# A change to a kernel

A Trainium2 kernel in raw Bass. Each change is traced through the code before it is run; then its result is given, and at the end why.

## The inputs

From the reference program:

~~~python
D_MODEL = 1024
BATCH = 1
SEQ = 512
DEPTH = 4
N_MIXERS = 3
N_A = (DEPTH + 2) // 3
N_B = (DEPTH + 1) // 3
N_C = DEPTH // 3
RMS_EPS = 1e-6
LN_EPS = 1e-5
ROPE_THETA = 10000.0
D_FF = -(-8 * D_MODEL // (3 * 256)) * 256
GM_CHUNK = 128
GM_WIDTH = 2 * D_MODEL
GM_GROUPS = 8
NSA_HEADS = 16
NSA_KV_GROUPS = 4
NSA_HPG = NSA_HEADS // NSA_KV_GROUPS
NSA_HEAD_DIM = D_MODEL // NSA_HEADS
NSA_KV = NSA_KV_GROUPS * NSA_HEAD_DIM
CMP_LEN = 32
CMP_STRIDE = 16
CMP_HIDDEN = 4 * NSA_HEAD_DIM
SEL_LEN = 64
N_SELECT = 8
WIN = 512
NSA_Q_BLOCK = 64
NSA_IN = NSA_HEADS * NSA_HEAD_DIM + 6 * NSA_KV + 3 * NSA_HEADS
RET_HEADS = 4
RET_QK_DIM = D_MODEL // RET_HEADS
RET_V_DIM = 2 * RET_QK_DIM
RET_CHUNK = 128
RET_IN = 2 * RET_HEADS * RET_QK_DIM + 2 * RET_HEADS * RET_V_DIM
kernel_name = "hybrid_gmlp_nsa_retention_trunk"
_drawn_inputs = setup_inputs
def setup_inputs(seed: int = 0) -> dict:
    key = jax.random.key(seed)
    ks = jax.random.split(key, 24)
    f32 = jnp.float32
    def dense(k, shape, fan_in):
        return jax.random.normal(k, shape, f32) * (fan_in ** -0.5)
    def gain(k, shape):
        return 1.0 + 0.05 * jax.random.normal(k, shape, f32)
    x = jax.random.normal(ks[0], (BATCH, SEQ, D_MODEL), f32)
    offs = jax.random.randint(ks[1], (BATCH, 1), 0, 4096, dtype=jnp.int32)
    positions = (offs + jnp.arange(SEQ, dtype=jnp.int32)[None, :]).astype(jnp.int32)
    return {
        "x": x,
        "positions": positions,
        "norm_g": gain(ks[2], (DEPTH, 4, D_MODEL)),
        "ffn_w_gate": dense(ks[3], (DEPTH, D_MODEL, D_FF), D_MODEL),
        "ffn_w_up": dense(ks[4], (DEPTH, D_MODEL, D_FF), D_MODEL),
        "ffn_w_down": dense(ks[5], (DEPTH, D_FF, D_MODEL), D_FF),
        "gm_w_in": dense(ks[6], (N_A, D_MODEL, 2 * GM_WIDTH), D_MODEL),
        "gm_ln_g": gain(ks[7], (N_A, GM_WIDTH)),
        "gm_ln_b": 0.02 * jax.random.normal(ks[8], (N_A, GM_WIDTH), f32),
        "gm_w_s": dense(ks[9], (N_A, GM_GROUPS, GM_CHUNK, GM_CHUNK), GM_CHUNK),
        "gm_b_s": 1.0 + 0.1 * jax.random.normal(ks[10], (N_A, GM_GROUPS, GM_CHUNK), f32),
        "gm_w_out": dense(ks[11], (N_A, GM_WIDTH, D_MODEL), GM_WIDTH),
        "nsa_w_in": dense(ks[12], (N_B, D_MODEL, NSA_IN), D_MODEL),
        "nsa_cmp_pe": 0.1 * jax.random.normal(ks[13], (N_B, 2, CMP_LEN, NSA_HEAD_DIM), f32),
        "nsa_cmp_w1": dense(ks[14], (N_B, 2, CMP_LEN * NSA_HEAD_DIM, CMP_HIDDEN), CMP_LEN * NSA_HEAD_DIM),
        "nsa_cmp_w2": dense(ks[15], (N_B, 2, CMP_HIDDEN, NSA_HEAD_DIM), CMP_HIDDEN),
        "nsa_w_out": dense(ks[16], (N_B, NSA_HEADS * NSA_HEAD_DIM, D_MODEL), NSA_HEADS * NSA_HEAD_DIM),
        "ret_w_in": dense(ks[17], (N_C, D_MODEL, RET_IN), D_MODEL),
        "ret_gn_g": gain(ks[18], (N_C, RET_HEADS * RET_V_DIM)),
        "ret_w_out": dense(ks[19], (N_C, RET_HEADS * RET_V_DIM, D_MODEL), RET_HEADS * RET_V_DIM),
    }
def setup_inputs(seed=0):
    import zlib
    import numpy as np
    out = dict(_drawn_inputs(seed))
    spreads = {}
    factors = {'gm_ln_b': 4.012}
    for name, (base, spread) in spreads.items():
        noise = np.random.default_rng([zlib.crc32(name.encode()), seed]).standard_normal(out[name].shape)
        drawn = base * np.exp(spread * noise) if base else spread * noise
        out[name] = __import__('jax').numpy.asarray(drawn.astype(out[name].dtype))
    for name, factor in factors.items():
        out[name] = (out[name] * factor).astype(out[name].dtype)
    return out
~~~

## The kernel

This version passes the check below. Parts that the changes do not touch are left out, as marked.

~~~python
from contextlib import ExitStack
import numpy as np
import concourse.bass as bass
from concourse import mybir
P = 128
SEQ = 512
D_MODEL = 1024
DT = D_MODEL // P
CH = SEQ // P
D_FF = 2816
FT = D_FF // P
KMAX = 8
SLOTS = 4
AHEAD = 3
BANKS = 4
HALF = SEQ // 2
ENTRY = 3
# ... lines 18 to 26 left out
H_NSA = 16
G_NSA = 4
HD = 64
# ... lines 30 to 34 left out
MASKED = -1e30
# ... lines 36 to 43 left out
AX = mybir.AxisListType
# ... lines 45 to 50 left out
    a = 6.28125
    b = float(np.round((2 * np.pi - a) * 2 ** 20) / 2 ** 20)
    return a, b, float(np.float32(2 * np.pi - a - b))
TWO_PI = _two_pi()
NSA_UNITS = ([(m * P, "q") for m in range(8)] + [(1024 + m * P, "kc") for m in range(2)] + [(1280 + m * P, "vc") for m in range(2)]
# ... lines 56 to 62 stand in the diff
VALUES = ("vs", "vw", "gate")
def loop(eng, iters, step, peel_first=0, peel_last=0):
    for i in range(peel_first):
        step(i)
    middle = iters - peel_first - peel_last
# ... lines 68 to 72 left out
def half(hf):
    return slice(HALF * hf, HALF * hf + HALF)
# ... lines 75 to 78 left out
def wait(eng, sem, value):
    if not isinstance(value, int) or value > 0:
        eng.wait_ge(sem, value)
# ... lines 82 to 86 left out
        kind = layer % 3
# ... lines 88 to 106 left out
def build(nc, x, positions, norm_g, ffn_w_gate, ffn_w_up, ffn_w_down,
# ... lines 108 to 112 left out
    with ctx:
        at = [(nc.sbuf_base + 63) // 64 * 64]
        def place(name, shape, dt=f32, offset=None):
            size = int(np.prod(shape[1:])) * 4
            if offset is None:
                offset = at[0]
                at[0] += size
            return nc.alloc_sbuf_tensor_at(name, shape, dt, offset=offset)
# ... lines 121 to 128 left out
        B = at[0]
        at[0] += 2 * FT * SEQ * 4
        work = place("work", [P, 6, SEQ])
# ... lines 132 to 136 left out
        ident = place("ident", [P, P])
# ... lines 138 to 147 left out
        KB = 1024
# ... lines 149 to 173 left out
        rp = [place(f"rp{m}", [P, SEQ - m * P], f32, B + 76 * KB + sum(SEQ - k * P for k in range(m)) * 4) for m in range(CH)]
# ... lines 175 to 182 left out
        nq = place("nq", [P, 8, SEQ], f32, B)
        kd = place("kd", [P, 2, G_NSA, SEQ], f32, B + 16 * KB)
        o_hi = place("o_hi", [P, DT, SEQ], f32r, B)
        o_lo = place("o_lo", [P, DT, SEQ], f32r, B + 16 * KB)
        vt = place("vt", [P, 2, CH, 2 * P], f32, B + 32 * KB)
        kc2 = place("kc2", [P, 2, G_NSA, SEQ], f32, B + 40 * KB)
        gt = place("gt", [P, CH, P], f32, B + 56 * KB)
        n_cos = place("n_cos", [P, SEQ], f32, B + 58 * KB)
        n_sin = place("n_sin", [P, SEQ], f32, B + 60 * KB)
# ... lines 192 to 198 stand in the diff
        w2 = place("w2", [P, 2, 2, P], f32, B + 69 * KB)
        perm = place("perm", [P, P], f32, B + 71 * KB)
        h1k = place("h1k", [P, 2, G_NSA, 32], f32, B + 72 * KB)
        h1v = place("h1v", [P, 2, G_NSA, P], f32, B + 75 * KB)
        stg = place("stg", [P, 2, G_NSA, 32], f32, B + 74 * KB)
# ... lines 204 to 212 stand in the diff
        otok = place("otok", [P, CH, D_MODEL], f32, off_a)
        def psum(name, n):
            return ctx.enter_context(nc.psum_tensor(name, [P, n, SEQ], f32))
        acc = psum("acc", BANKS)
        tr = psum("tr", 2)
        st = psum("st", 2)
# ... lines 219 to 268 left out
            return PL[b // 2]
        def step_of(b, hf, t):
            return 2 * DT * b + DT * hf + t + 1
        def squares_of(t):
# ... lines 273 to 280 stand in the diff
            def load(n, slot, src, kt):
                wait(sp, lo_done, n - SLOTS + 1)
                sp.dma_start(w_raw[:, slot, 0:kt, :], src.rearrange("(k p) m -> p k m", p=P)).then_inc(loaded[slot], 16)
            def stream(n0, iters, U, src, kts, peel_first=0):
# ... lines 285 to 288 left out
            def cols(w, r0, r1, c):
# ... lines 290 to 296 left out
            for L in PL:
                l, z = L["layer"], L["z"]
                first = 1 if L["n_in"] == 0 else 0
                if L["kind"] == 0:
                    for j in range(16):
                        n, grp, kq = L["n_in"] + j, j // 4, j % 4
                        wait(sp, lo_done, n - SLOTS + 1)
# ... lines 304 to 315 left out
                if L["kind"] == 1:
                    for u, (c0, _) in enumerate(NSA_UNITS):
                        load(L["n_in"] + u, (L["n_in"] + u) % SLOTS, nsa_w_in[z, :, c0:c0 + P], DT)
                        if u == ENTRY + 1:
                            sp.wait_ge(a_lo_done, 2 * DT * (L["b_in"] + 1))
                            sp.dma_start(perm[:, :], c_perm).then_inc(n_tab_in, 16)
                            sp.dma_start(causal[:, :], c_causal).then_inc(n_tab_in, 16)
                            sp.dma_start(cmp_bias[:, :, :], c_cmp_bias).then_inc(n_tab_in, 16)
                            sp.dma_start(cmp_keep[:, :, :], c_cmp_keep).then_inc(n_tab_in, 16)
                            for br in range(2):
                                for side in range(2 - br):
                                    sp.dma_start(w2[:, br, :, side * HD:(side + 1) * HD],
                                                 nsa_cmp_w2[z, br].rearrange("(k p) n -> p k n", p=P)).then_inc(n_tab_in, 16)
# ... lines 329 to 345 left out
        def _(pe):
# ... lines 347 to 350 left out
            def entry(b):
# ... lines 352 to 375 left out
                slot, bank = (n0 + ENTRY) % SLOTS, (o0 + ENTRY) % BANKS
# ... lines 377 to 488 left out
            def piece(n0, o0, G, j, k, rhs_hi, rhs_lo):
                slot, bank, kk = (n0 + j) % SLOTS, (o0 + j // G) % BANKS, (j % G) * KMAX + k
# ... lines 491 to 498 left out
            def dense(n0, o0, iters, U, kts, rhs_hi, rhs_lo, peel_first=0, after=None, entry_of=None, begun=0, operand=None, tail_of=None):
                G = len(kts)
# ... lines 501 to 503 left out
                def step(i):
                    for j in range(U):
                        slot, bank, t = (n0 + j) % SLOTS, (o0 + j // G) % BANKS, j % G
# ... lines 507 to 530 left out
            def gmlp(L):
# ... lines 532 to 534 left out
                for grp in range(1, VAL_GROUPS):
                    for kq in range(4):
                        n = n0 + 4 * grp + kq
                        pe.wait_ge(lo_done, n + 1)
                        for c in range(CH):
                            if kq == 0:
                                pe.wait_ge(gelu_done, 2 * M * z + 4 * (grp - 1) + c + 1)
                            for kk in range(2):
                                k, at_c = 2 * kq + kk, slice(c * P, (c + 1) * P)
# ... lines 544 to 586 left out
            def attention(L):
# ... lines 588 to 596 left out
                for u in range(len(NSA_UNITS) + 1):
                    if u < len(NSA_UNITS):
                        slot, bank = (n0 + u) % SLOTS, (o0 + u) % BANKS
# ... lines 600 to 613 left out
                    if kind in ROPED:
                        pe.wait_ge(acc_free, o0 + v + 1)
                        bank_read(v - 2)
                        pe.matmul(tr[:, v % 2, :], perm[:, :], work[:, v % 2, :], start=True, stop=True).then_inc(rot_done, 1)
# ... lines 618 to 626 left out
                for br in range(2):
                    pe.wait_ge(w1v_in if br else w1k_in, 16)
                    for j in range(16):
                        pe.wait_ge(stg_ready, 16 * br + j + 1)
# ... lines 631 to 649 left out
                pe.matmul(tr[:, 1, 0:G_NSA * N_CMP], perm[:, :], work[:, 0, 0:G_NSA * N_CMP], start=True, stop=True).then_inc(kcmp_rot, 1)
# ... lines 651 to 653 left out
                for c in range(CH + 1):
                    if c < CH:
                        wait(pe, sm_done, c - 1)
                        for hd in [*range(0, H_NSA, 2), *range(1, H_NSA, 2)]:
# ... lines 658 to 660 left out
                            last = pe.matmul(acc[:, c % 2, 32 * hd:32 * hd + N_CMP], nq[side_of(hd), hd // 2, c * P:(c + 1) * P],
                                             kcr[side_of(hd), hd // 4, 0:N_CMP], start=True, stop=True)
                        last.then_inc(sc_mm, 1)
                    v = c - 1
                    if v >= 0:
                        pe.wait_ge(pc_done, v + 1)
                        wait(pe, pc_t, v - 1)
                        for g in range(G_NSA):
                            last = pe.transpose(tr[:, v % 2, g * P:(g + 1) * P], ex[:, v % 2, g * P:(g + 1) * P], ident[:, :])
# ... lines 670 to 672 left out
                        wait(pe, ocmp_done, v)
                        for g in range(G_NSA):
                            last = pe.matmul(acc[:, 2 + g // 2, (g % 2) * 2 * P:(g % 2 + 1) * 2 * P], pt[:, v % 2, g * P:(g + 1) * P], vblk[:, g, :],
                                             start=True, stop=True)
# ... lines 677 to 716 stand in the diff
                    for c in range(CH):
                        last = pe.transpose(tr[:, t % 2, c * P:(c + 1) * P], otok[:, c, t * P:(t + 1) * P], ident[:, :])
                    last.then_inc(ot_tr, 1)
                    if t >= 2:
# ... lines 721 to 726 left out
            def retention(L):
                n0, o0 = L["n_in"], L["o_in"]
                def norm_mean(hd):
                    pe.wait_ge(o_sum, hd * 3)
                    pe.wait_ge(r_ready, L["b_in"] + 1)
                    pe.matmul(st[:, 0, :], ones[:, :], SS[:, :], start=True, stop=True).then_inc(r_mean_mm, 1)
                def norm_var(hd):
                    pe.wait_ge(ro_csum, hd * 3)
                    pe.matmul(st[:, 0, :], ones[:, :], SS[:, :], start=True, stop=True).then_inc(r_var_mm, 1)
                def head(i):
                    later = not (isinstance(i, int) and i == 0)
                    for j in range(12):
                        slot, bank = (n0 + j) % SLOTS, (o0 + j) % BANKS
# ... lines 740 to 744 left out
                        wait(pe, acc_free, i * 20 + (o0 + j - BANKS + 1))
# ... lines 746 to 749 left out
                        if 5 <= j <= 8:
                            e = j - 5
                            pe.wait_ge(acc_free, i * 20 + (o0 + 4 + e + 1))
                            wait(pe, rv_done, i * 4 + (e - 1))
# ... lines 754 to 761 left out
                    for m in range(CH):
                        bank = (o0 + m) % BANKS
# ... lines 764 to 769 left out
                    for e in range(4):
                        bank = (o0 + e) % BANKS
# ... lines 772 to 813 left out
        def _(act):
# ... lines 815 to 830 left out
            def residual(b):
                G = last_tile_units(b)
# ... lines 833 to 852 left out
            def boundary(b):
                n0, o0 = stage_start(b)
                G = last_tile_units(b)
# ... lines 856 to 911 left out
            def duplicate(v):
                kind = NSA_UNITS[v][1]
                i, t = nth(v, ROPED), nth(v, (kind,))
                br = 0 if kind == "ks" else 1
# ... lines 916 to 926 left out
            for L in PL:
                z, b = L["z"], L["b_in"]
                if L["kind"] == 0:
                    M, n0, o0 = GM_TILES, L["n_in"], L["o_in"]
                    def gelu_v(grp, c):
                        if c < CH - 1:
                            act.wait_ge(v_mm, 12 * z + 3 * grp + c + 1)
                        else:
                            act.wait_ge(unit_done, n0 + 4 * grp + 4)
# ... lines 936 to 944 left out
                    for grp in range(1, VAL_GROUPS):
                        for kq in range(4):
                            split_unit(n0 + 4 * grp + kq + AHEAD)
                            if grp == 2 and kq == 0:
                                act.wait_ge(ws_tr, z + 1)
                                act.activation(ws_t[:, :, :].rearrange("p (a g) t -> p a (g t)", a=2), tr[:, :, :], ACT.Copy).then_inc(ws_t_done, 1)
                            if grp == 3 and kq == 0:
                                act.wait_ge(ws_sum_mm, z + 1)
                                act.activation(ws_sum[:, :, :].rearrange("p (a g) t -> p a (g t)", a=2), st[:, :, :], ACT.Copy).then_inc(ws_sum_done, 1)
                        for c in range(CH):
                            gelu_v(grp, c)
                    def high(m):
                        act.wait_ge(pm_done, M * z + m + 1)
                        act.activation(g_hi[m], gu[:, m, :], ACT.Copy).then_inc(g_hi_done, 1)
# ... lines 959 to 968 left out
                    for m in range(M // 2, M):
                        high(m)
                if L["kind"] == 1:
                    n0, o0 = L["n_in"], L["o_in"]
# ... lines 973 to 979 stand in the diff
                            ahead(n0, 0, 1, u)
                        if kind in ("kc", "vc"):
                            t = nth(u, ("kc", "vc"))
                            act.wait_ge(acc_free, o0 + u + 1)
                            for side in range(2):
                                for l2 in range(2):
                                    last = act.activation(kc2[l2 * HD:(l2 + 1) * HD, t // 2, 2 * (t % 2) + side, 0:SEQ - l2],
                                                          work[side * HD:(side + 1) * HD, u % 2, l2:SEQ], ACT.Copy)
                            last.then_inc(kc_done, 1)
                        if kind == "gate":
                            act.wait_ge(acc_free, o0 + u + 1)
                            act.activation(work[:, u % 2, :], work[:, u % 2, :], ACT.Sigmoid).then_inc(sig_done, 1)
                        v = u - 1
                        kind = NSA_UNITS[v][1] if v >= 0 else ""
                        if kind in VALUES:
                            i = nth(v, VALUES)
                            act.wait_ge(nv_tr, i + 1)
                            src = tr[:, v % 2, :].rearrange("p (c t) -> p c t", c=CH)
                            dst = gt[:, :, :] if kind == "gate" else vt[:, i // 2, :, (i % 2) * P:(i % 2 + 1) * P]
                            act.activation(dst, src, ACT.Copy).then_inc(nv_done, 1)
# ... lines 1000 to 1003 left out
                    for br in range(2):
                        act.dma_start(w1[:, br, :, :], nsa_cmp_w1[z, br].rearrange("(j p) n -> p j n", p=P)).then_inc(w1v_in if br else w1k_in, 16)
                    act.wait_ge(n_zero, 4)
                    for br in range(2):
                        act.wait_ge(cmp_mm, 16 * (br + 1))
                        for hh in range(2):
                            src = acc[:, 2 * br + hh, 0:G_NSA * 32].rearrange("p (g n) -> p g n", g=G_NSA)[:, :, 0:N_CMP]
                            dst = h1k[:, hh, :, 0:N_CMP]
                            if br:
                                dst = h1v[:, hh, :, :].rearrange("p g (r n) -> p g r n", n=32)[:, :, :, 0:N_CMP]
                                src = src.unsqueeze(2).broadcast_to([P, G_NSA, 4, N_CMP])
# ... lines 1015 to 1017 left out
                    for r in range(4):
                        act.activation(vblk[32 * r:32 * r + 32, :, HD * r:HD * (r + 1)],
                                       st[32 * r:32 * r + 32, 0, 0:G_NSA * HD].rearrange("p (g d) -> p g d", g=G_NSA), ACT.Copy).then_inc(vblk_done, 1)
                    for c in range(CH):
                        act.wait_ge(sm_done, c + 1)
                        rows32 = ex[:, c % 2, :].rearrange("p (h n) -> p h n", h=H_NSA)[:, :, 0:N_CMP]
                        act.activation(rows32, rows32, ACT.Exp).then_inc(pexp, 1)
# ... lines 1025 to 1038 stand in the diff
                if L["kind"] == 2:
                    act.dma_start(decay[:, :, :], c_decay).then_inc(tab_in, 16)
                    def head(i):
                        later = not (isinstance(i, int) and i == 0)
                        for j in range(12):
# ... lines 1044 to 1050 left out
                            if 5 <= j <= 8:
                                e = j - 5
                                act.wait_ge(rv_tr, i * 4 + (e + 1))
                                act.activation(rv[:, :, e * P:(e + 1) * P], tr[:, e % 2, :].rearrange("p (c t) -> p c t", c=CH),
                                               ACT.Copy).then_inc(rv_done, 1)
# ... lines 1056 to 1064 left out
                    def split_y(t0, t1):
                        for t in range(t0, t1):
                            act.activation(y_hi[t], ry[:, t, :], ACT.Copy).then_inc(y_hi_done, 1)
# ... lines 1068 to 1081 left out
                def swiglu(i):
                    for j in range(4):
# ... lines 1084 to 1086 left out
                        if j % 2 == 0:
                            act.wait_ge(acc_free, i * 4 + (L["o_up"] + j + 1))
                            act.activation(work[:, 2 * p, :], work[:, 2 * p, :], ACT.Silu).then_inc(silu_done, 1)
                        else:
                            act.wait_ge(hid_mul, q + 1)
                            act.activation(hid_hi[:, i * 2 + p, :], work[:, 2 * p, :], ACT.Copy).then_inc(hid_hi_done, 1)
# ... lines 1093 to 1095 left out
            for k in range(2 * CH):
                act.wait_ge(y_tr, k + 1)
                act.activation(y_tok[:, k // 2, (k % 2) * SEQ:(k % 2 + 1) * SEQ], tr[:, k % 2, :], ACT.Copy).then_inc(y_sb, 1)
        @block.vector
        def _(dve):
# ... lines 1101 to 1117 left out
            def residual(b):
                G = last_tile_units(b)
# ... lines 1120 to 1128 left out
            def boundary(b):
                n0, o0 = stage_start(b)
                G, last = last_tile_units(b), b == N_BOUND
                bank = (o0 - 1) % BANKS
# ... lines 1133 to 1207 left out
            def trig(L):
                def link(ins):
                    trig_count[0] += 1
                    ins.then_inc(trig_step, 1)
                    dve.wait_ge(trig_step, trig_count[0])
# ... lines 1213 to 1226 left out
            def attention(L):
                n0, o0 = L["n_in"], L["o_in"]
                step_count = [0]
                def link(ins):
                    step_count[0] += 1
                    ins.then_inc(dve_step, 1)
                    dve.wait_ge(dve_step, step_count[0])
                dve.wait_ge(tab_moved, 32 * (L["tab"] + 1))
                for u in range(len(NSA_UNITS) + 1):
                    if u < len(NSA_UNITS):
# ... lines 1237 to 1250 left out
                        else:
                            dve.tensor_tensor(dst, src, R[:, :], ALU.mult).then_inc(acc_free, 1)
                    v = u - 1
                    if v >= 0 and NSA_UNITS[v][1] in ROPED:
# ... lines 1255 to 1262 left out
                        dve.tensor_tensor(work[:, 4 + v % 2, :], tr[:, v % 2, :], n_sin[:, :], ALU.mult).then_inc(rope_t, 1)
                dve.wait_ge(kc_done, 4)
                dve.wait_ge(n_tab_in, 16 * 7)
                for br in range(2):
                    for j in range(16):
                        k = 16 * br + j
                        wait(dve, cmp_mm, k - 1)
                        dve.tensor_scalar(stg[:, j % 2, :, 0:N_CMP], kc2[:, br, :, 2 * j:2 * j + CMP_STRIDE * (N_CMP - 1) + 1:CMP_STRIDE],
                                          lnp[:, 80 + 16 * br + j:81 + 16 * br + j], None, ALU.add).then_inc(stg_ready, 1)
# ... lines 1272 to 1281 left out
                dve.tensor_copy(kx, tr[:, 0, 0:G_NSA * N_CMP]).then_inc(kcmp_x, 1)
# ... lines 1283 to 1286 left out
                dve.tensor_tensor(kcr[:, :, 0:N_CMP], by_group(kt), by_group(kr), ALU.add).then_inc(kcmp_done, 1)
                def per_head(ap):
                    return ap.unsqueeze(2).broadcast_to([P, H_NSA, N_CMP])
                def gate(c, branch):
                    return gt[:, c, NSA_GATE0 + branch:NSA_GATE0 + branch + 3 * (H_NSA - 1) + 1:3]
                def compressed_out(c):
                    dve.wait_ge(pvc_mm, c + 1)
                    dve.tensor_tensor(otok[:, c, :].rearrange("p (h d) -> p h d", d=HD), acc[:, 2:4, :].rearrange("p a (h d) -> p (a h) d", d=HD),
                                      csm[:, c, :].unsqueeze(2).broadcast_to([P, H_NSA, HD]), ALU.mult).then_inc(ocmp_done, 1)
                dve.wait_ge(n_zero, 4)
                dve.wait_ge(nv_done, 5)
                for c in range(CH):
                    rows32 = ex[:, c % 2, :].rearrange("p (h n) -> p h n", h=H_NSA)[:, :, 0:N_CMP]
                    scores = acc[:, c % 2, :].rearrange("p (h n) -> p h n", h=H_NSA)[:, :, 0:N_CMP]
                    over = [P, H_NSA, N_CMP]
                    dve.wait_ge(sc_mm, c + 1)
                    wait(dve, pc_tr, c - 1)
                    link(dve.tensor_tensor(rows32, scores, cmp_bias[:, c, 0:N_CMP].unsqueeze(1).broadcast_to(over), ALU.add))
                    link(dve.tensor_reduce(cmx[:, c, :], rows32, AX.X, ALU.max))
                    dve.tensor_tensor(rows32, rows32, per_head(cmx[:, c, :]), ALU.subtract).then_inc(sm_done, 1)
                    dve.wait_ge(pexp, c + 1)
                    link(dve.tensor_tensor(rows32, rows32, cmp_keep[:, c, 0:N_CMP].unsqueeze(1).broadcast_to(over), ALU.mult))
                    link(dve.tensor_reduce(csm[:, c, :], rows32, AX.X, ALU.add))
                    link(dve.tensor_scalar(csm[:, c, :], csm[:, c, :], 1e-30, None, ALU.max))
                    link(dve.reciprocal(csm[:, c, :], csm[:, c, :]))
                    dve.tensor_tensor(csm[:, c, :], csm[:, c, :], gate(c, 0), ALU.mult).then_inc(pc_done, 1)
                    if c >= 1:
# ... lines 1314 to 1345 stand in the diff
            dve.memset(ones[:, :], 1.0).then_inc(ones_ready, 1)
            dve.wait_ge(cols_done, 1)
            dve.tensor_copy(gain[:, :, :], tr[:, 0, 0:P]).then_inc(gain_ready, 1)
            dve.wait_ge(cols_done, 2)
            dve.tensor_copy(lnp[:, :], tr[:, 1, 0:112]).then_inc(gain_ready, 1)
# ... lines 1351 to 1354 left out
            for L in PL:
                z, b = L["z"], L["b_in"]
                if L["kind"] == 0:
                    n0, o0, M = L["n_in"], L["o_in"], GM_TILES
                    def stats(grp, c):
                        dve.wait_ge(gelu_done, 2 * M * z + 4 * grp + c + 1)
                        dve.bn_stats(vstat[:, c, grp, :], gvt[:, c, VAL_W * grp:VAL_W * (grp + 1)]).then_inc(v_stat, 1)
                    for grp in range(VAL_GROUPS):
# ... lines 1363 to 1371 left out
                    dve.tensor_scalar(vsd[:, :], vmv[:, :, 1], LN_EPS, None, ALU.add).then_inc(var_rd, 1)
# ... lines 1373 to 1375 left out
                    def gate_in(m):
                        dve.scalar_tensor_tensor(work[:, m % 2, 0:P], ws_sum[:, m // 2, :], lnp[:, 32 + M * z + m:33 + M * z + m],
                                                 bs[:, m // 2, :], ALU.mult, ALU.add).then_inc(bt_done, 1)
                        dve.wait_ge(mix_done, M * z + m + 1)
                        dve.wait_ge(bt_done, M * z + m + 1)
                        wait(dve, pm_done, M * z + m - 2 if m >= 3 else 0)
                        dve.scalar_tensor_tensor(work[:, 2 + m % 3, :].rearrange("p (c t) -> p c t", c=CH),
                                                 tr[:, m % 2, :].rearrange("p (c t) -> p c t", c=CH), lnp[:, M * z + m:M * z + m + 1],
                                                 work[:, m % 2, 0:P].unsqueeze(1).broadcast_to([P, CH, P]),
                                                 ALU.mult, ALU.add).then_inc(xb_done, 1)
                    for j in range(M):
                        split_unit(n0 + 16 + j + AHEAD)
                        if j == 0:
                            dve.wait_ge(var_root, z + 1)
                            dve.reciprocal(vsd[:, :], vsd[:, :]).then_inc(rstd_ready, 1)
                            dve.wait_ge(r_ready, L["b_in"] + 1)
                            dve.wait_ge(rstd_ready, z + 1)
                            for c in range(2):
                                dve.tensor_scalar(gvt[:, c, :], gvt[:, c, :], vmv[:, c, 0:1], vsd[:, c:c + 1], ALU.subtract, ALU.mult).then_inc(vn_done, 1)
                        leave(n0 + 16 + j, gu[:, j, :], (o0 + j) % BANKS, R[:, :])
                        if j == 0:
                            for c in range(2, CH):
                                dve.tensor_scalar(gvt[:, c, :], gvt[:, c, :], vmv[:, c, 0:1], vsd[:, c:c + 1], ALU.subtract, ALU.mult).then_inc(vn_done, 1)
# ... lines 1399 to 1413 left out
                if L["kind"] == 2:
# ... lines 1415 to 1449 left out
                    def head(i):
# ... lines 1451 to 1475 left out
                        for m in range(CH):
                            dve.wait_ge(rs_done, i * 4 + (m + 1))
                            dve.scalar_tensor_tensor(rp[m][:, :], acc[:, (o0 + m) % BANKS, 0:SEQ - m * P], R_QK ** -0.5,
                                                     decay[:, i, 0:SEQ - m * P], ALU.mult, ALU.mult).then_inc(acc_free, 1)
                        for e in range(4):
                            dve.wait_ge(ro_done, i * 4 + (e + 1))
                            dve.tensor_copy(ro[:, e, :], acc[:, (o0 + e) % BANKS, :]).then_inc(acc_free, 1)
# ... lines 1483 to 1495 left out
                def swiglu(i):
                    for j in range(4):
                        if not begun_split(i, j):
                            ahead(L["n_up"], i, 4, j)
                        if j % 2 == 0:
                            wait(dve, hid_lo_done, i * 2 + (L["q_up"] + j // 2 - 1))
# ... lines 1502 to 1506 left out
        def _(pool):
            def residual_sum(b):
                wait(pool, stat_f, 2 * (b - 1))
                pool.memset(SS[:, :], 0.0).then_inc(ss_sum, 1)
                for t in range(DT - 1):
                    pool.wait_ge(f_sq, (DT - 1) * (b - 1) + t + 1)
                    pool.wait_ge(ss_sum, DT * (b - 1) + t + 1)
                    pool.tensor_tensor(SS[:, :], SS[:, :], sq[:, t % 2, :], ALU.add).then_inc(ss_sum, 1)
            pool.dma_start(ident[:, :], c_identity).then_inc(id_in, 16)
            for c in range(CH):
                pool.dma_start(x_tok[:, c, :], x[0, c * P:(c + 1) * P, :]).then_inc(x_in_a if c < CH // 2 else x_in_b, 16)
            for L in PL:
                z, b = L["z"], L["b_in"]
                if L["kind"] == 0:
# ... lines 1521 to 1524 left out
                    for m in range(M):
                        pool.wait_ge(gelu_done, 2 * M * z + M + m + 1)
                        pool.wait_ge(xb_done, M * z + m + 1)
                        pool.tensor_tensor(gu[:, m, :], work[:, 2 + m % 3, :], gu[:, m, :], ALU.mult).then_inc(pm_done, 1)
                if L["kind"] == 1:
# ... lines 1530 to 1532 left out
                    pool.memset(ex[:, 0, :], 0.0).then_inc(n_zero, 1)
                    pool.memset(ex[:, 1, :], 0.0).then_inc(n_zero, 1)
                    for u, (_, kind) in enumerate(NSA_UNITS):
                        if kind not in ROPED:
                            continue
                        pool.wait_ge(rope_t, nth(u, ROPED) + 1)
                        t1, t2 = work[:, 2 + u % 2, :], work[:, 4 + u % 2, :]
                        if kind == "q":
# ... lines 1541 to 1553 stand in the diff
                        later = not (isinstance(i, int) and i == 0)
                        for k in range(2):
                            dst = rq if k == 0 else rk
                            pool.wait_ge(acc_free, i * 20 + (o0 + 2 * k + 2))
                            if later:
                                pool.wait_ge(rs_done, i * 4)
                            pool.tensor_tensor(dst[:, 0, :], work[:, 0, :], work[:, 2, :], ALU.subtract)
                            pool.tensor_tensor(dst[:, 1, :], work[:, 3, :], work[:, 1, :], ALU.add).then_inc(rope_out, 1)
# ... lines 1562 to 1564 left out
                    def output_sum(i):
                        if not (isinstance(i, int) and i == 0):
                            pool.wait_ge(r_var_rd, i)
                        for e in range(1, 4):
# ... lines 1569 to 1571 left out
                            pool.tensor_tensor(SS[:, :], ro[:, 0, :] if e == 1 else SS[:, :], ro[:, e, :], ALU.add).then_inc(o_sum, 1)
                    def square_sum(hd):
                        pool.wait_ge(r_mu_ready, hd)
                        for e in range(1, 4):
# ... lines 1576 to 1578 left out
                            pool.tensor_tensor(SS[:, :], sq[:, 0, :] if e == 1 else SS[:, :], sq[:, e % 2, :], ALU.add).then_inc(ro_csum, 1)
# ... lines 1580 to 1583 left out
                def swiglu(i):
                    for p in range(2):
# ... lines 1586 to 1588 left out
                        pool.tensor_tensor(work[:, 2 * p, :], work[:, 2 * p, :], work[:, 2 * p + 1, :], ALU.mult).then_inc(hid_mul, 1)
# ... lines 1590 to 1594 left out
def constants():
# ... lines 1596 to 1605 left out
    causal = np.where(p[None, :] <= p[:, None], 0.0, MASKED)
# ... lines 1607 to 1625 left out
~~~

## The check

Each version is built for the chip and then run in the instruction-level simulator with its race detector on. The run must end, and the outputs must be finite and agree with the reference within bounds. A version can fail by a data race, a semaphore race, a deadlock, NaN or inf, wrong values, a read of memory that it has not written, or a refusal by the build. The simulator fills memory that was never written with NaN and refuses most reads of bytes that still belong to an earlier tile. The race detector takes semaphore waits and drains, with what follows from them, as order. Queue order serves between TensorE's matmuls and transposes, except in the row-tile case below; on another engine it does not order a compute instruction's write after an earlier compute instruction's read, whatever the distance. It also counts as data races, when nothing orders them, two engines on one PSUM bank and 32-partition quadrant, reads included; two matmuls from different row tiles of one tiling mode into one bank and quadrant; and two Pool instructions in which different Q7 cores both read or both write the same 16 partitions, the cores being counted from each operand's start partition. A wait on an engine's compute instruction covers its earlier compute instructions. Most reads of SBUF or PSUM bytes last written under another tensor's name are refused, padding included.

## Change 1, to the kernel above

~~~diff
--- before.py
+++ after.py
@@ -56,7 +56,10 @@
              + [(1536 + m * P, "ks") for m in range(2)] + [(1792 + m * P, "vs") for m in range(2)]
              + [(2048 + m * P, "kw") for m in range(2)] + [(2304 + m * P, "vw") for m in range(2)] + [(2480, "gate")])
 NSA_GATE0 = 80
-PAIRS = [(c, br, hp) for c in range(CH) for br in range(2) for hp in range(H_NSA // 2)]
+PARTS = [[(3, (0, 1), (0, 0))], [(2, (0, 1), (0, 0)), (0, (0, 1), (384, 384))], [(1, (0, 1), (0, 0))]]
+STEPS = [(br, hp, kind) for br in range(2) for hp in range(H_NSA // 2) for kind in range(len(PARTS))]
+def exps_through(s):
+    return sum(2 * len(PARTS[kind]) for _, _, kind in STEPS[:max(s + 1, 0)])
 def nth(u, kinds):
     return sum(kind in kinds for _, kind in NSA_UNITS[:u])
 ROPED = ("q", "ks", "kw")
@@ -192,7 +195,7 @@
         cmp_bias = place("cmp_bias", [P, CH, 32], f32, B + 62 * KB)
         cmp_keep = place("cmp_keep", [P, CH, 32], f32, B + 62 * KB + 512)
         kcr = place("kcr", [P, G_NSA, 32], f32, B + 63 * KB)
-        causal_r = place("causal_r", [P, P], f32r, B + 63 * KB + 512)
+        causal_r = place("causal_r", [P, 2, P], f32r, B + 73 * KB)
         ident_r = place("ident_r", [P, P], f32r, B + 64 * KB)
         causal = place("causal", [P, P], f32, B + 64 * KB + 512)
         vblk = place("vblk", [P, G_NSA, 2 * P], f32, B + 65 * KB)
@@ -204,9 +207,9 @@
         pt = place("pt", [P, 4, SEQ], f32, off_lo)
         ex = place("ex", [P, 4, SEQ], f32, B + 79 * KB)
         SM = B + 87 * KB + 64
-        nm = place("nm", [P, 4, 2], f32, SM)
-        rs = place("rs", [P, 2, H_NSA], f32, SM + 32)
-        scl = place("scl", [P, 2, H_NSA], f32, SM + 160)
+        nm = place("nm", [P, 4, 4], f32, SM)
+        rs = place("rs", [P, 2, 2 * CH], f32, SM + 64)
+        scl = place("scl", [P, 2, 2 * CH], f32, SM + 128)
         cmx = place("cmx", [P, CH, H_NSA], f32, SM + 288)
         csm = place("csm", [P, CH, H_NSA], f32, SM + 544)
         w1 = place("w1", [P, 2, 16, CMP_HIDDEN], f32, off_a)
@@ -273,8 +276,8 @@
             return sq[:, t // 2, half(t % 2)] if t < 4 else work[:, t // 2 - 2, half(t % 2)]
         def side_of(hd):
             return slice(HD * (hd % 2), HD * (hd % 2) + HD)
-        def pair_bank(p):
-            return acc[:, 0:2, :] if p % 2 == 0 else st[:, :, :]
+        def step_bank(s):
+            return acc[:, 0:2, :] if s % 2 == 0 else st[:, :, :]
         block = ctx.enter_context(nc.Block())
         @block.sync
         def _(sp):
@@ -677,40 +680,52 @@
                         last.then_inc(pvc_mm, 1)
                 pe.wait_ge(mask_r, 2)
                 pe.wait_ge(pc_done, CH)
-                for p in range(len(PAIRS) + 2):
-                    if p < len(PAIRS):
-                        c, br, hp = PAIRS[p]
-                        bank = pair_bank(p)
-                        wait(pe, exp_done, 2 * p - 2)
-                        for hd in (2 * hp, 2 * hp + 1):
-                            pe.matmul(bank[:, hd % 2, 0:(c + 1) * P], nq[side_of(hd), hp, c * P:(c + 1) * P],
-                                      kd[side_of(hd), br, hd // 4, 0:(c + 1) * P], start=True, stop=False)
-                        for hd in range(2):
-                            last = pe.matmul(bank[:, hd, c * P:(c + 1) * P], ident_r[:, :], causal_r[:, :], start=False, stop=True)
+                for s in range(len(STEPS) + 2):
+                    if s < len(STEPS):
+                        br, hp, kind = STEPS[s]
+                        bank = step_bank(s)
+                        wait(pe, exp_done, exps_through(s - 2))
+                        for c, banks, cols in PARTS[kind]:
+                            for x in range(2):
+                                pe.matmul(bank[:, banks[x], cols[x]:cols[x] + (c + 1) * P], nq[side_of(x), hp, c * P:(c + 1) * P],
+                                          kd[side_of(x), br, hp // 2, 0:(c + 1) * P],
+                                          start=c > 0, stop=False)
+                        if kind == 0:
+                            for x in range(2):
+                                last = pe.matmul(bank[:, x, 3 * P:4 * P], ident_r[:, :], causal_r[:, 0, :], start=False, stop=True)
+                        elif kind == 1:
+                            for x in range(2):
+                                last = pe.matmul(bank[:, x, 2 * P:4 * P], ident_r[:, :], causal_r[:, :, :], start=False, stop=True)
+                        else:
+                            for x in range(2):
+                                last = pe.matmul(bank[:, x, P:2 * P], ident_r[:, :], causal_r[:, 0, :], start=False, stop=True)
                         last.then_inc(s_mm, 1)
-                    v = p - 1
-                    if 0 <= v < len(PAIRS):
-                        c = PAIRS[v][0]
-                        pe.wait_ge(exp_done, 2 * v + 2)
+                    v = s - 1
+                    if 0 <= v < len(STEPS):
+                        pe.wait_ge(exp_done, exps_through(v))
                         wait(pe, pt_done, v)
-                        for hd in range(2):
-                            for kb in range(c + 1):
-                                last = pe.transpose(tr[:, hd, kb * P:(kb + 1) * P], ex[:, 2 * (v % 2) + hd, kb * P:(kb + 1) * P], ident[:, :])
+                        for x in range(2):
+                            for k in range(2 if STEPS[v][2] == 2 else CH):
+                                last = pe.transpose(tr[:, x, k * P:(k + 1) * P], ex[:, 2 * (v % 2) + x, k * P:(k + 1) * P], ident[:, :])
                         last.then_inc(t_mm, 1)
-                    v = p - 2
+                    v = s - 2
                     if v >= 0:
-                        c, br, hp = PAIRS[v]
+                        br, hp, kind = STEPS[v]
+                        g = v // len(PARTS)
                         pe.wait_ge(pt_done, v + 1)
-                        if hp == 0:
+                        if kind == 0:
                             pe.wait_ge(ocmp_done, CH)
-                            wait(pe, o_rd, 2 * c + br)
-                        for hd in (2 * hp, 2 * hp + 1):
-                            for kb in range(c + 1):
-                                last = pe.matmul(acc[:, 2 + hd // 8, (hd % 8) * HD:(hd % 8 + 1) * HD], pt[:, 2 * (v % 2) + hd % 2, kb * P:(kb + 1) * P],
-                                                 vt[:, br, kb, (hd // 4) * HD:(hd // 4 + 1) * HD], start=kb == 0, stop=kb == c)
+                            wait(pe, o_rd, g - 1)
+                        for c, banks, cols in PARTS[kind]:
+                            for x in range(2):
+                                to = (2 * c + x) * HD
+                                for kb in range(c + 1):
+                                    at_k = cols[x] + kb * P
+                                    last = pe.matmul(acc[:, 2 + g % 2, to:to + HD], pt[:, 2 * (v % 2) + banks[x], at_k:at_k + P],
+                                                     vt[:, br, kb, hp // 2 * HD:(hp // 2 + 1) * HD], start=kb == 0, stop=kb == c)
                         last.then_inc(pv_mm, 1)
-                pe.wait_ge(o_add, 2 * CH)
-                pe.wait_ge(o_rd, 2 * CH)
+                pe.wait_ge(o_add, H_NSA)
+                pe.wait_ge(o_rd, H_NSA)
                 for t in range(DT):
                     if t >= 2:
                         pe.wait_ge(o_lo_done, t - 1)
@@ -973,7 +988,7 @@
                     for u in range(len(NSA_UNITS) + 1):
                         if u == 10:
                             act.wait_ge(n_tab_in, 16 * 7)
-                            act.activation(causal_r[:, :], causal[:, :], ACT.Copy).then_inc(mask_r, 1)
+                            act.activation(causal_r[:, :, :], causal[:, :].unsqueeze(1).broadcast_to([P, 2, P]), ACT.Copy).then_inc(mask_r, 1)
                             act.activation(ident_r[:, :], ident[:, :], ACT.Copy).then_inc(mask_r, 1)
                         kind = NSA_UNITS[u][1] if u < len(NSA_UNITS) else ""
                         if kind and u >= 2:
@@ -1025,14 +1040,17 @@
                         act.wait_ge(pc_tr, c + 1)
                         wait(act, pvc_mm, c - 1)
                         act.activation(pt[:, c % 2, :], tr[:, c % 2, :], ACT.Copy).then_inc(pc_t, 1)
-                    for p, (c, br, hp) in enumerate(PAIRS):
-                        act.wait_ge(max_done, p + 1)
-                        wait(act, t_mm, p - 1)
-                        if hp == 0:
-                            wait(act, rs_inv, 2 * c + br - 1)
-                        for hd in range(2):
-                            act.activation(ex[:, 2 * (p % 2) + hd, 0:(c + 1) * P], pair_bank(p)[:, hd, 0:(c + 1) * P], ACT.Exp,
-                                           bias=nm[:, p % 4, hd:hd + 1], accum_out=rs[:, br, 2 * hp + hd:2 * hp + hd + 1]).then_inc(exp_done, 1)
+                    for s, (br, hp, kind) in enumerate(STEPS):
+                        g = s // len(PARTS)
+                        act.wait_ge(max_done, s + 1)
+                        wait(act, t_mm, s - 1)
+                        if kind == 0:
+                            wait(act, rs_inv, g - 1)
+                        for i, (c, banks, cols) in enumerate(PARTS[kind]):
+                            for x in range(2):
+                                at_c = slice(cols[x], cols[x] + (c + 1) * P)
+                                act.activation(ex[:, 2 * (s % 2) + banks[x], at_c], step_bank(s)[:, banks[x], at_c], ACT.Exp,
+                                               bias=nm[:, s % 4, 2 * i + x:2 * i + x + 1], accum_out=rs[:, g % 2, 2 * c + x:2 * c + x + 1]).then_inc(exp_done, 1)
                     for t in range(DT):
                         act.wait_ge(ot_tr, t + 1)
                         act.activation(o_hi[:, t, :], tr[:, t % 2, :], ACT.Copy).then_inc(o_hi_done, 1)
@@ -1314,32 +1332,40 @@
                         compressed_out(c - 1)
                 dve.wait_ge(pc_done, CH)
                 compressed_out(CH - 1)
-                n = len(PAIRS)
-                for p in range(n + 2):
-                    if p < n:
-                        c = PAIRS[p][0]
-                        dve.wait_ge(s_mm, p + 1)
-                        wait(dve, exp_done, 2 * p - 6)
-                        dve.tensor_reduce(nm[:, p % 4, :], pair_bank(p)[:, :, 0:(c + 1) * P], AX.X, ALU.max, negate=True).then_inc(max_done, 1)
-                    v = p - 1
+                n = len(STEPS)
+                for s in range(n + 2):
+                    if s < n:
+                        kind, bank = STEPS[s][2], step_bank(s)
+                        dve.wait_ge(s_mm, s + 1)
+                        wait(dve, exp_done, exps_through(s - 4))
+                        if kind == 0:
+                            last = dve.tensor_reduce(nm[:, s % 4, 0:2], bank, AX.X, ALU.max, negate=True)
+                        elif kind == 1:
+                            dve.tensor_reduce(nm[:, s % 4, 0:2], bank[:, :, 0:3 * P], AX.X, ALU.max, negate=True)
+                            last = dve.tensor_reduce(nm[:, s % 4, 2:4], bank[:, :, 3 * P:4 * P], AX.X, ALU.max, negate=True)
+                        else:
+                            last = dve.tensor_reduce(nm[:, s % 4, 0:2], bank[:, :, 0:2 * P], AX.X, ALU.max, negate=True)
+                        last.then_inc(max_done, 1)
+                    v = s - 1
                     if 0 <= v < n:
-                        c = PAIRS[v][0]
                         dve.wait_ge(t_mm, v + 1)
                         wait(dve, pv_mm, v - 1)
-                        dve.tensor_copy(pt[:, 2 * (v % 2):2 * (v % 2) + 2, 0:(c + 1) * P], tr[:, :, 0:(c + 1) * P]).then_inc(pt_done, 1)
-                    v = p - 2
-                    if v >= 0 and PAIRS[v][2] == H_NSA // 2 - 1:
-                        c, br, _ = PAIRS[v]
-                        grp = 2 * c + br
-                        wait(dve, o_rd, grp - 1)
-                        link(dve.reciprocal(scl[:, br, :], rs[:, br, :]))
-                        dve.tensor_tensor(scl[:, br, :], scl[:, br, :], gate(c, 1 + br), ALU.mult).then_inc(rs_inv, 1)
-                        dve.wait_ge(rs_inv, grp + 1)
+                        cols = 2 * P if STEPS[v][2] == 2 else SEQ
+                        dve.tensor_copy(pt[:, 2 * (v % 2):2 * (v % 2) + 2, 0:cols], tr[:, :, 0:cols]).then_inc(pt_done, 1)
+                    v = s - 2
+                    if v >= 0 and STEPS[v][2] == len(PARTS) - 1:
+                        br, hp, _ = STEPS[v]
+                        g = v // len(PARTS)
+                        gates = gt[:, :, NSA_GATE0 + 1 + br + 6 * hp:NSA_GATE0 + 1 + br + 6 * hp + 4:3]
+                        wait(dve, o_rd, g - 1)
+                        link(dve.reciprocal(scl[:, g % 2, :], rs[:, g % 2, :]))
+                        dve.tensor_tensor(scl[:, g % 2, :].rearrange("p (c x) -> p c x", x=2), scl[:, g % 2, :].rearrange("p (c x) -> p c x", x=2),
+                                          gates, ALU.mult).then_inc(rs_inv, 1)
+                        dve.wait_ge(rs_inv, g + 1)
                         dve.wait_ge(pv_mm, v + 1)
-                        wait(dve, o_add, grp - 1)
-                        dve.tensor_tensor(work[:, 2 * br:2 * br + 2, :].rearrange("p a (h d) -> p (a h) d", d=HD),
-                                          acc[:, 2:4, :].rearrange("p a (h d) -> p (a h) d", d=HD),
-                                          scl[:, br, :].unsqueeze(2).broadcast_to([P, H_NSA, HD]), ALU.mult).then_inc(o_rd, 1)
+                        wait(dve, o_add, g - 1)
+                        dve.tensor_tensor(work[:, g % 2, :].rearrange("p (e d) -> p e d", d=HD), acc[:, 2 + g % 2, :].rearrange("p (e d) -> p e d", d=HD),
+                                          scl[:, g % 2, :].unsqueeze(2).broadcast_to([P, 2 * CH, HD]), ALU.mult).then_inc(o_rd, 1)
                 for t in range(DT):
                     dve.wait_ge(o_hi_done, t + 1)
                     dve.tensor_tensor(o_lo[:, t, :], tr[:, t % 2, :], o_hi[:, t, :].bitcast(f32), ALU.subtract).then_inc(o_lo_done, 1)
@@ -1541,13 +1567,13 @@
                             pool.tensor_tensor(nq[:, u, :], t1, t2, ALU.add).then_inc(n_rope, 1)
                         else:
                             pool.tensor_tensor(t1, t1, t2, ALU.add).then_inc(n_rope, 1)
-                    for grp in range(2 * CH):
+                    for g in range(H_NSA):
                         pool.wait_ge(ocmp_done, CH)
-                        pool.wait_ge(o_rd, grp + 1)
-                        if grp:
-                            pool.wait_ge(o_add, grp)
-                        c, br = grp // 2, grp % 2
-                        pool.tensor_tensor(otok[:, c, :], otok[:, c, :], work[:, 2 * br:2 * br + 2, :].rearrange("p a t -> p (a t)"), ALU.add).then_inc(o_add, 1)
+                        pool.wait_ge(o_rd, g + 1)
+                        if g:
+                            pool.wait_ge(o_add, g)
+                        at_hp = slice(g % 8 * P, (g % 8 + 1) * P)
+                        pool.tensor_tensor(otok[:, :, at_hp], otok[:, :, at_hp], work[:, g % 2, :].rearrange("p (c d) -> p c d", c=CH), ALU.add).then_inc(o_add, 1)
                 if L["kind"] == 2:
                     o0 = L["o_in"]
                     def head(i):
~~~

### Trace

1. Inventory, in diff order.
 - `PAIRS` (64 entries) becomes `PARTS`, `STEPS` (2·8·3 = 48) and `exps_through`.
 - `causal_r` grows to [P,2,P] and moves to B+73 KB.
 - `nm`, `rs`, `scl` are resized, `rs` and `scl` also moved.
 - `pair_bank` becomes `step_bank`.
 - PE: score, mask, transpose and value matmuls are regrouped; output goes to bank `acc[:, 2 + g % 2]`, and the final waits count 16.
 - ACT: the mask copy is broadcast, and exps run per part with new `rs` and `nm` indices.
 - DVE: maxima, the `pt` copy, scale and output go per group g into `work[:, g % 2]`.
 - Pool: 16 adds into column slices of `otok`.

2. Space. `causal_r` takes 2·128·4 = 1024 bytes, 73 to 74 KB. `w2` is 69 to 71, `perm` 71 to 71.5, `h1k` (2·4·32·4 = 1024) 72 to 73, `stg` 74 to 75, `h1v` (4096) 75 to 79. `nm` is 64 bytes at SM, `rs` 64 at SM+64, `scl` 64 at SM+128, ending at 192 before `cmx` at 288. `csm` ends at SM+800, which is B+87 KB+864, inside the 88 KB region. No printed attention buffer overlaps another here.

3. Are the bytes at 73 KB still read by an earlier phase? The region is reserved for 2·FT·SEQ·4 bytes, so an earlier phase may have used them. ACT writes `causal_r` after `act.wait_ge(n_tab_in, 16 * 7)`, and those DMAs are issued after `sp.wait_ge(a_lo_done, 2 * DT * (L["b_in"] + 1))`. That is the gate that protects `perm` and `causal` nearby. The layouts of lines 149 to 173 are not printed. PE reads the mask after `mask_r` 2.

4. Written bits in the scores. Kind 0: c=3, `start=c > 0` true, columns 0:512 of banks 0 and 1, then the mask on 384:512. Kind 2: c=1, true, columns 0:256, mask on 128:256. Kind 1: c=2 starts and covers 0:384; c=0 then writes 384:512 with start False. Does c=0 add onto old scores? The Trainium skill (PSUM) says a first matmul clears the bits of the whole 2 KiB bank on the quadrants it writes, here all four, and a later one overwrites where a bit is clear. So c=0 overwrites and sets bits; the mask over 256:512 with both `causal_r` copies then adds to both diagonals. Had c=0 used start True, it would have cleared c=2's bits before its mask; the flag avoids that.

5. Row tiles. x=0 uses partitions 0:64 and only bank 0; x=1 uses 64:128 and only bank 1, since every `banks` is (0, 1). Two half-row tiles never share a bank. The mask matmuls contract all 128 partitions, the same pattern as before. The mask's moving operand is [P,2,P] against an output [P,256]: 256 elements each, contiguous, under 512. Whether the builder compares dimension lists for a matmul is not printed.

6. Indices. Head 2hp+x gives `side_of(x)`, `nq[..., hp, ...]` and KV group hp//2, equal to hd//4. The transposes cover 4, 4 and 2 blocks; in kind 1, columns 0:384 hold c=2 and 384:512 hold c=0, all written by the exps. The `pt` copy takes 512, 512, 256. Value matmuls read `at_k = cols[x] + kb * P`: 384 for c=0, 0..256 for c=2. Outputs land at (2c+x)·64, eight slices filling one bank. Each chain over kb finishes before the next start clears bits, and the data stays.

7. Maxima. Kind 1 writes `nm` 0:2 from columns 0:384 and 2:4 from 384:512; ACT reads `2 * i + x`, i=0 for c=2 and i=1 for c=0. Only the second reduction increments `max_done`, and a wait on it covers the first. Slot s%4 is rewritten after `exps_through(s - 4)`.

8. Counts. Exps per step are 2, 4, 2. `exps_through(0)`=2, (1)=6, (2)=8, (47)=128. PE at s=2 waits for 2 (step 0 exps) before reusing `acc` 0:2; at s=3 for 6 before `st`; at s=25 for exps through 23, which is 64. Steps 0 and 1 wait for nothing there, but `pc_done` CH precedes them, so the DVE score reads are finished. `ex` slot reuse: ACT waits `t_mm` s−1, which is transposes through s−2. `tr`: PE waits `pt_done` v. `pt`: DVE waits `pv_mm` v−1, so step v−2's reads are done.

9. Group buffers. `rs[g%2]`: ACT at step 3g waits `rs_inv` g−1, so group g−2 has been consumed. DVE's read of `rs` follows `t_mm` v+1, behind all exps of that step, and ACT's earlier ones are covered. All eight columns 2c+x are written by the three kinds. `scl[g%2]`: `o_rd` g−1 covers the read by g−2; the reciprocal is linked, and the product is awaited through `rs_inv` g+1.

10. Bank conflict on `acc` 2 and 3? Group g writes bank 2+g%2. PE waits `o_rd` g−1 at kind 0, so DVE's read for g−2 is finished; DVE reads g only after `pv_mm` v+1, v=3g+2. During that read PE works on bank 2+(g+1)%2. For g=0 and 1, `ocmp_done` CH closes the earlier DVE reads of both banks. Score banks: ACT waits for the last max and PE for the last exp.

11. Deadlock? At iteration s=4, DVE finishes group 0 (v=2) and needs `pv_mm` 3, from PE iteration 4. That needs transposes of step 3: exps of step 3, `max_done` 4 from DVE iteration 3, and `rs_inv` 0. PE's transposes need `pt_done` 3, given in DVE iteration 3. ACT at s=6 needs `rs_inv` 1, given in DVE iteration 4, ahead of max 6. The last group ends at v=47, DVE iteration 49, which PE also reaches. The tail waits of 16 match 48/3 groups.

12. Gates and sum. `gates` begins at 81+br+6hp with step 3, two elements; the largest is 127, stop 128. Shape [P,4,2] matches `(c x)`. `work[:, g%2]` is laid out c·128+x·64+d, and Pool adds it to `otok[:, :, g%8·P ...]`, with g%8 = hp. `work` reuse waits `o_add` g−1; Pool orders its own adds by `o_add`. Each Q7 core keeps its own partitions.

13. Names. `x` becomes local in the ACT body; the input `x` is used in print by Pool, in another function. Lines 815 to 830 of ACT are not printed, so nothing is concluded from them.

14. Weighing. No fault was found in counts, addresses or orders. The riskiest new access is c=0's score matmul without start beside c=2's in one bank; `start=c > 0`, with c=2 issued first, closes it through the bank-wide clear. The remaining doubts are the matmul operand shape and unprinted region users. The forecast is that it passes.

Verdict before the run: it passes the check (chance of passing: 84 in 100).

### Result

The version passed the check. It also gave the right result on a Trainium2 chip.

## Why change 1 passed

A near version failed with a data race:

~~~text
PsumBankConflict: PSUM bank conflict (core 0): PE WRITE(acc) and the earlier PE WRITE(acc) both use PSUM bank 0, partitions 0-31, and nothing orders them: the earlier instruction is PE instruction #3916 and engine PE is only synchronized with PE instructions through #3901. PSUM collision: two Tensor Engine matmuls from different row tiles (stationary operands at SBUF partitions 0 and 64, tiling mode 64x128) write the same PSUM bank quadrant (partitions 0-127 and 0-127) without ordering. The PE array runs different row tiles of one tiling mode concurrently; on trn2 this is NRT error 1004 (PSUM_COLLISION) at 4 or more fp32 columns per matmul and silently wrong sums at 1-2 columns.
[cut]
~~~

From that version to this one (the hunks that bear on the fault; 4 others are left out):

~~~diff
--- before.py
+++ after.py
@@ -57,5 +57,5 @@
              + [(2048 + m * P, "kw") for m in range(2)] + [(2304 + m * P, "vw") for m in range(2)] + [(2480, "gate")])
 NSA_GATE0 = 80
-PARTS = [[(3, (0, 1), (0, 0))], [(2, (0, 1), (0, 0)), (0, (0, 1), (384, 384))], [(1, (0, 0), (0, 256))]]
+PARTS = [[(3, (0, 1), (0, 0))], [(2, (0, 1), (0, 0)), (0, (0, 1), (384, 384))], [(1, (0, 1), (0, 0))]]
 STEPS = [(br, hp, kind) for br in range(2) for hp in range(H_NSA // 2) for kind in range(len(PARTS))]
 def exps_through(s):
@@ -690,5 +690,5 @@
                                 pe.matmul(bank[:, banks[x], cols[x]:cols[x] + (c + 1) * P], nq[side_of(x), hp, c * P:(c + 1) * P],
                                           kd[side_of(x), br, hp // 2, 0:(c + 1) * P],
-                                          start=kind == 0 or c == 2 or (c == 1 and x == 0), stop=False)
+                                          start=c > 0, stop=False)
                         if kind == 0:
                             for x in range(2):
~~~

The place most easily broken is the half-row score matmuls. `nq[side_of(x), hp, ...]` puts the stationary operand at SBUF partition 0 for x=0 and at 64 for x=1, so the two are different row tiles. Nothing orders one behind the other. The page on PSUM and the message both state the rule: matmuls from different row tiles may not be in one bank and quadrant together.

The near version gave kind 2 the part `(1, (0, 0), (0, 256))`. There `bank[:, banks[x], cols[x]:cols[x] + (c + 1) * P]` sent both tiles to bank 0, in disjoint columns, which does not help. The first such step is s=2, whose `step_bank` is `acc`. Its two score matmuls are the likely pair; the message gives bank 0 of `acc` and stationary partitions 0 and 64.

The passing line has `(1, (0, 1), (0, 0))`. Every part now sends x=0 to the first bank and x=1 to the second. Kind 1 puts c=2 and c=0 in one bank, but there each bank's two half-row writes come from the same row tile, where queue order serves. `start=c > 0` also lets c=0 write without clearing the bits of c=2, since the PSUM page gives a bank-wide clear.

The trace in hindsight. The forecast was right. Step 5 decided it: every `banks` is (0, 1), so the two half-row tiles stay in separate banks, which is what the near version lacked. Step 4 closed the accumulation flags. Step 14 ranked the start flag as riskiest, while the near run failed on the bank placement that step 5 had closed. Step 3 left the earlier users of the 73 KB bytes to unprinted lines, step 5 the matmul operand shape, and step 13 a name in unprinted ACT lines. The simulator pass settles all three for the build and the check, and the separate chip run gave the right result.

To carry over. When score matmuls with operands at partitions 0 and 64 are packed into shared PSUM banks, check that no bank and quadrant receives two row tiles of one tiling mode unless a wait or an explicit drain separates them; disjoint columns do not help. Where parts share a bank, check also which one's start clears the bits.
